# A change to a kernel

A Trainium2 kernel in raw Bass for eight cores. Each change is traced through the code before it is run; then its result is given, and at the end why.

## The inputs

From the reference program:

~~~python
D_MODEL = 1024
BATCH = 16
SEQ = 2048
DEPTH = 1
HEAD_DIM = 64
ATTN_GROUPS = ((128, 1), (512, 4), (2048, 16))
ATTN_WIDTH = 3 * D_MODEL // 4
N_ATTN_HEADS = ATTN_WIDTH // HEAD_DIM
HEADS_PER_GROUP = N_ATTN_HEADS // len(ATTN_GROUPS)
ATTN_OUT_WIDTH = HEADS_PER_GROUP * HEAD_DIM
FOURIER_WIDTH = D_MODEL // 4
FOURIER_GROUPS = 4
FOURIER_GROUP_DIM = FOURIER_WIDTH // FOURIER_GROUPS
ROPE_THETA = 500000.0
ROPE_DIM = HEAD_DIM // 4
MEM_LEN = 256
CROSS_HEADS = 4
CROSS_HEAD_DIM = D_MODEL // CROSS_HEADS
D_FF = 4 * D_MODEL
QUERY_BLOCK = 64
EPS = 1e-6
IN_WIDTH = FOURIER_WIDTH + 3 * ATTN_WIDTH + 2 * D_MODEL
NEG_BIG = -1e30
kernel_name = 'hybrid_fourier_dilated_encoder_block'
def setup_inputs(seed: int = 0) -> dict:
    key = jax.random.key(seed)
    ks = jax.random.split(key, 20)
    f32 = jnp.float32
    def nrm(k, shape, fan_in):
        return jax.random.normal(k, shape, f32) * (fan_in ** -0.5)
    def gain(k, shape):
        return 1.0 + 0.01 * jax.random.normal(k, shape, f32)
    return {
        'x': jax.random.normal(ks[0], (BATCH, SEQ, D_MODEL), f32),
        'mem': jax.random.normal(ks[1], (BATCH, MEM_LEN, D_MODEL), f32),
        'norm_mix': gain(ks[2], (DEPTH, D_MODEL)),
        'w_in': nrm(ks[3], (DEPTH, D_MODEL, IN_WIDTH), D_MODEL),
        'fourier_mix': nrm(ks[4], (DEPTH, FOURIER_GROUPS, FOURIER_GROUP_DIM, FOURIER_GROUP_DIM), FOURIER_GROUP_DIM),
        'w_fourier_branch': nrm(ks[5], (DEPTH, FOURIER_WIDTH, D_MODEL), FOURIER_WIDTH),
        'w_attn_branch': nrm(ks[6], (DEPTH, ATTN_OUT_WIDTH, D_MODEL), ATTN_OUT_WIDTH),
        'w_mix_out': nrm(ks[7], (DEPTH, D_MODEL, D_MODEL), D_MODEL),
        'norm_cross': gain(ks[8], (DEPTH, D_MODEL)),
        'norm_mem': gain(ks[9], (DEPTH, D_MODEL)),
        'w_cq': nrm(ks[10], (DEPTH, D_MODEL, D_MODEL), D_MODEL),
        'w_ckv': nrm(ks[11], (DEPTH, D_MODEL, 2 * D_MODEL), D_MODEL),
        'w_co': nrm(ks[12], (DEPTH, D_MODEL, D_MODEL), D_MODEL),
        'norm_mlp': gain(ks[13], (DEPTH, D_MODEL)),
        'w_up': nrm(ks[14], (DEPTH, D_MODEL, D_FF), D_MODEL),
        'w_down': nrm(ks[15], (DEPTH, D_FF, D_MODEL), D_FF),
        'norm_final': gain(ks[16], (D_MODEL,)),
    }
~~~

## The kernel

This version passes the check below. Parts that the changes do not touch are left out, as marked.

~~~python
import contextlib
import numpy as np
import ml_dtypes
import concourse.bass as bass
import concourse.mybir as mybir
from concourse.bass_utils import run_bass_kernel_spmd
F32 = mybir.dt.float32
BF16 = mybir.dt.bfloat16
AF = mybir.ActivationFunctionType
ALU = mybir.AluOpType
S = 2048
D = 1024
# ... lines 13 to 19 left out
        self.sem = sem
        self.values = values.setdefault(name, {})
        self.n = 0
    def one(self, key):
        self.n += 1
        self.values[key] = self.n
        return 1
# ... lines 27 to 30 left out
    def at(self, key):
        return self.values.get(key, 1)
# ... lines 33 to 36 left out
    def wait_ge(self, sem, value):
        if self.past.get(sem.num, 0) < value:
            self.past[sem.num] = value
            self.e.wait_ge(sem, value)
class Banks:
# ... lines 42 to 45 left out
    def take(self, b, edge, key):
        before = self.ends[b]
        self.ends[b] = (edge, key)
        self.bank[edge.name, key] = b
        return before
    def ring(self, edge, key, lo=0):
        b = lo + self.n[lo] % (8 - lo)
        self.n[lo] += 1
        return b, self.take(b, edge, key)
    def of(self, edge, key):
        return self.bank.get((edge.name, key), 0)
# ... lines 57 to 65 left out
        before = self.ends.get(self.order[i - self.n], self.none) if i >= self.n else self.none
# ... lines 67 to 71 left out
def host_constants():
# ... lines 73 to 87 left out
    first, last = left & (kp >= 64), right & (kp < 64)
    band = np.abs(kp - q) <= 64
# ... lines 90 to 106 left out
    last = np.zeros((128, 512))
    last[0:1] = table(np.cos, 2 * q, np.array([[512]]))
    rows = [table(np.cos, 2 * q, t), last, table(np.cos, 2 * q + 1, t), -table(np.sin, 2 * q, t), -table(np.sin, 2 * q + 1, t + 1)]
# ... lines 110 to 128 left out
CONST_SPECS = [
# ... lines 130 to 132 left out
    ('ropec', [128, S], BF16), ('ropes', [128, S], BF16), ('alt', [128, 1], BF16),
]
W_SPECS = [
    ('norm_mix', [D]), ('w_in', [D, 4608]), ('fourier_mix', [4, 64, 64]), ('w_fourier_branch', [256, D]),
    ('w_attn_branch', [256, D]), ('w_mix_out', [D, D]), ('norm_cross', [D]), ('norm_mem', [D]),
    ('w_cq', [D, D]), ('w_ckv', [D, 2 * D]), ('w_co', [D, D]), ('norm_mlp', [D]),
    ('w_up', [D, 4 * D]), ('w_down', [4 * D, D]), ('norm_final', [D]),
# ... lines 140 to 185 stand in the diff
    dr = {}
    dr['x'] = nc.dram_tensor("x", [nseq, S, D], F32, kind="ExternalInput").ap()
    dr['mem'] = nc.dram_tensor("mem", [nseq, 256, D], F32, kind="ExternalInput").ap()
    for name, shp in W_SPECS:
        dr[name] = nc.dram_tensor(name, shp, F32, kind="ExternalInput").ap()
    for name, shp, dt in CONST_SPECS:
        dr[name] = nc.dram_tensor(name, shp, dt, kind="ExternalInput").ap()
    out_d = nc.dram_tensor("out", [nseq, S, D], F32, kind="ExternalOutput").ap()
    sizes = [('const', 2816), ('memnT', 2048), ('wring', NSLOT * 4096), ('hT', 8 * 2048), ('temps', 4096),
             ('yfT', 2 * 2048), ('ya', 4 * 2048), ('X', 16 * 1024 * 2), ('U', 15360)]
    off, total = {}, 0
    for name, n in sizes:
        off[name] = total
        total += n
    with contextlib.ExitStack() as es:
        A = es.enter_context(nc.sbuf_tensor("arena", [128, total], BF16))
        PSt = es.enter_context(nc.psum_tensor("ps", [128, 8, 512], F32))
# ... lines 203 to 207 left out
        def view(at, size, dt=BF16, pat=None, **kw):
            v = A[:, at:at + size]
            if dt == F32:
                v = v.bitcast(F32)
            return v.rearrange(pat, **kw) if pat else v
        def psf(b):
            return PSt[:, b, :]
# ... lines 215 to 218 left out
        band = view(c0 + 384, 128)
# ... lines 220 to 225 left out
        fmst = view(c0 + 2304, 128, pat="p (j d) -> p j d", j=2)
        fm32 = view(c0 + 2432, 256, F32, pat="p (j d) -> p j d", j=2)
        altc = view(c0 + 2688, 2)[:, 0:1]
        memnT = view(off['memnT'], 2048, pat="p (c m) -> p c m", c=8)
        wslots = [view(off['wring'] + i * 4096, 4096, pat="p (a b) -> p a b", a=8) for i in range(NSLOT)]
        hT = view(off['hT'], 8 * 2048, pat="p (c t) -> p c t", c=8)
        xn = [view(off['temps'] + i * 1024, 1024) for i in range(4)]
        yfT = view(off['yfT'], 2 * 2048, pat="p (c t) -> p c t", c=2)
        yaT = view(off['ya'], 4096, pat="p (c t) -> p c t", c=2)
        ropec = view(off['ya'], 2048)
        ropes = view(off['ya'] + 2048, 2048)
# ... lines 237 to 243 stand in the diff
        X0, U0 = off['X'], off['U']
        xres = view(X0, 16 * 2048, F32, pat="p (n d) -> p n d", n=16)
        xin = [[view(o + i * 2048, 2048, F32) for i in range(4)] for o in (X0 + 8192, off['ya'])]
        memst = [view(off['yfT'] + i * 2048, 2048, F32) for i in range(2)]
        u32 = view(X0, 8192, F32, pat="p (c t) -> p c t", c=2)
        Z = view(X0, 17 * 256, pat="p (n z) -> p n z", n=17)
        even = view(X0 + 8192, 4 * 1032, F32, pat="p (c t) -> p c t", c=2)
        odd = view(X0 + 8192 + 4128, 4 * 1032, F32, pat="p (c t) -> p c t", c=2)
        FB = X0 + 16448
        dftm = view(X0 + 20800, 16 * 512, pat="p (n q) -> p n q", n=16)
# ... lines 254 to 258 left out
        acc = view(X0, 16384, F32, pat="p (h t) -> p h t", h=4)
        sets = [U0, X0 + 16384]
        qT = [view(o, 4096, pat="p (c t) -> p c t", c=2) for o in sets]
        kT = [view(o + 4096, 4352, pat="p (c t) -> p c t", c=2) for o in sets]
        vA = [view(o + 8448, 6528, pat="p (n c e) -> p n c e", n=17, c=2) for o in sets]
# ... lines 264 to 299 left out
        cos_put, sinr_put, qk_put = edge('cos_put'), edge('sinr_put'), edge('qk_put')
        pads_put, v_mm, v_put = edge('pads_put'), edge('v_mm'), edge('v_put')
        s_mm, p_exp, o_mm = edge('s_mm'), edge('p_exp'), edge('o_mm')
        p_mask = {'dve': edge('p_mask_dve'), 'pool': edge('p_mask_pool')}
        o_put = [edge('o_put_act'), edge('o_put_dve'), edge('o_put_dve')]
        den_ln, den_put, ya_put = edge('den_ln'), edge('den_put'), edge('ya_put')
        gate_mm = [edge('gate_mm%d' % i) for i in range(4)]
        tanh_put, branch_put, merged_put = edge('tanh_put'), edge('branch_put'), edge('merged_put')
        mix_mm, x1_put = edge('mix_mm'), edge('x1_put')
        k_mm, k_put, vt_mm, vt_put = edge('k_mm'), edge('k_put'), edge('vt_mm'), edge('vt_put')
# ... lines 310 to 314 left out
        ps = Banks(values, none)
        wp = Pieces(NSLOT, values, ('never', None))
        pe, act, dve, pool, sp = Queue(nc.tensor), Queue(nc.scalar), Queue(nc.vector), Queue(nc.gpsimd), Queue(nc.sync)
        def mm(out, lhsT, rhs, start, stop, shared=False):
            if shared:
                return pe.e.matmul(out, lhsT, rhs, start=start, stop=stop, skip_group_check=True)
# ... lines 321 to 326 stand in the diff
            if which == 'fin':
                return nseq * 50 + s * 16 + t
            return s * 50 + {'x': 0, 'mem': 16, 'cross': 18, 'mlp': 34}[which] + t
        def stat_column(n):
# ... lines 331 to 347 left out
        def pe_channels():
            for i in (4, 5, 6):
                pe.wait_ge(const_in[i].sem, const_in[i].at(0))
            for j in range(2):
                pe.wait_ge(fm_cast.sem, fm_cast.at(j))
                for t, bd in enumerate((bdcos, bdsin)):
# ... lines 354 to 356 left out
                    mm(psf(b)[:, 0:64], bd, fmst[:, j, :], True, True).then_inc(wz_mm.sem, wz_mm.one((j, t)))
# ... lines 358 to 368 left out
        def pe_dft(s):
            pe.wait_ge(wz_put.sem, wz_put.at((1, 1, 1)))
            pe.wait_ge(folds.sem, folds.at((s, 'last')))
# ... lines 372 to 391 left out
            for j in range(2):
                for par, (cos_part, sin_part) in enumerate(((range(0, 5), range(9, 13)), (range(5, 9), range(13, 17)))):
                    for part, put in ((sin_part, sin_put), (cos_part, yf_put)):
# ... lines 395 to 400 left out
                        m.then_inc(dft_read.sem, dft_read.one((s, j, par, put is yf_put)))
        def pe_project(s, g, n, lo):
            w, c, tg = qk_item(g, n)
            i = slot((s, w, g))
            pe.wait_ge(w_in[i].sem, w_in[i].at((s, w, g)))
            b, (e, k) = ps.ring(cos_put, (s, g, n), lo)
            pe.wait_ge(e.sem, e.at(k))
            for dc in range(8):
                m = mm(psf(b), wslots[i][:, dc, c * 128:(c + 1) * 128], hT[:, dc, tg * 512:(tg + 1) * 512], dc == 0, dc == 7)
            m.then_inc(qk_mm.sem, qk_mm.one((s, g, n)))
            wp.end((s, w, g), qk_mm, (s, g, n))
        def pe_permute(s, g, n, lo):
            pe.wait_ge(const_in[2].sem, const_in[2].at(0))
            b, (e, k) = ps.ring(sinr_put, (s, g, n), lo)
            pe.wait_ge(e.sem, e.at(k))
            pe.wait_ge(qb_put.sem, qb_put.at((s, g, n)))
            mm(psf(b), perm, cast_of(s, g, n), True, True).then_inc(perm_mm.sem, perm_mm.one((s, g, n)))
        def pe_values(s, g, t, lo):
            i = slot((s, 'v', g))
# ... lines 420 to 428 stand in the diff
            if s == 0:
                for t in range(4):
                    pe_turn(s, 'x', t)
            for tg in range(NTG):
                pe_u(s, tg)
                for i in range(4):
                    n = tg * 4 + i
                    pe_project(s, 0, n, 0)
                    if n > 0:
# ... lines 438 to 444 stand in the diff
                if t == 0:
                    pe_permute(s, 0, 15, 0)
                if s == 0 and t in (12, 13):
# ... lines 448 to 505 stand in the diff
            m.then_inc(k_mm.sem, k_mm.one((s, fc)))
            wp.end(key, k_mm, (s, fc))
        def pe_memory_value(s, fc):
# ... lines 509 to 515 stand in the diff
            m.then_inc(vt_mm.sem, vt_mm.one((s, fc)))
            wp.end(key, vt_mm, (s, fc))
        def pe_key_weights(s, n):
            half, h, pair = n // 8, n // 2 % 4, n % 2
# ... lines 520 to 522 left out
            b, (e, k) = ps.ring(kw_put, (s, n))
            pe.wait_ge(e.sem, e.at(k))
            pe.wait_ge(k_put.sem, k_put.at((s, 2 * h + 1)))
# ... lines 526 to 531 left out
        def pe_value_weights(s, n):
# ... lines 533 to 538 left out
            pe.wait_ge(vt_put.sem, vt_put.at((s, 2 * h + 1)))
# ... lines 540 to 543 left out
        def pe_gates(s):
# ... lines 545 to 548 left out
            for half in range(2):
                for tg in range(NTG):
                    cols = slice(tg * 512, (tg + 1) * 512)
                    for mc in range(half * 4, half * 4 + 4):
                        part = slice((mc % 4) * 128, (mc % 4 + 1) * 128)
                        for which, name in enumerate('fa'):
# ... lines 555 to 566 stand in the diff
                            m = mm(psf(b), wfb[:, j, mc * 128:(mc + 1) * 128], yfT[:, j, cols], j == 0, j == 1)
                        m.then_inc(gate_mm[2].sem, gate_mm[2].one((s, tg, mc)))
                        b, (e, k) = ps.ring(branch_put, (s, tg, mc, 1))
                        pe.wait_ge(e.sem, e.at(k))
                        pe.wait_ge(ya_put.sem, ya_put.at((s, tg, 1, 1)))
                        for c in range(2):
                            m = mm(psf(b), wab[:, c, mc * 128:(mc + 1) * 128], yaT[:, c, cols], c == 0, c == 1)
                        m.then_inc(gate_mm[3].sem, gate_mm[3].one((s, tg, mc)))
# ... lines 575 to 692 left out
        def staged_free(queue, s, t):
            k = out_sent[t % 2].values
            queue.wait_ge(out_sent[t % 2].sem, k.get((s, t - 2), k.get((s - 1, t + 14), 0)))
        def act_mean(n, xt, out):
# ... lines 697 to 699 left out
            act.e.activation(out=ST[:, 64 + c:65 + c], in_=ST[:, c:c + 1], func=AF.Identity, scale=1.0 / D, bias=negh[:, 1:2]).then_inc(mean_put.sem, mean_put.one(n))
# ... lines 701 to 714 left out
        def act_u(s, tg):
# ... lines 716 to 718 left out
            for j in range(2):
                act.wait_ge(u_mm.sem, u_mm.at((s, tg, j)))
                act.e.activation(out=u32[:, j, tg * 512:(tg + 1) * 512], in_=psf(ps.of(u_put, (s, tg, j))), func=AF.Copy).then_inc(u_put.sem, u_put.one((s, tg, j)))
        def act_dft(s):
            for n in range(1, 9, 2):
                act.wait_ge(z_mm.sem, z_mm.at((s, n)))
                act.e.activation(out=Z[:, 2 * n:2 * n + 2, :], in_=psf(ps.of(z_put[0], (s, n))), func=AF.Copy).then_inc(z_put[0].sem, z_put[0].one((s, n)))
            act.wait_ge(mid_mm.sem, mid_mm.at(s))
            b = ps.of(mid_put, (s, 1))
            for j in range(2):
                act.e.activation(out=yfT[:, j, 1024:1025], in_=psf(b)[:, j:j + 1], func=AF.Copy).then_inc(mid_put.sem, mid_put.one((s, j)))
            for j in range(2):
                for par in range(2):
                    act.wait_ge(dft_read.sem, dft_read.at((s, j, par, False)))
                    if j > 0:
                        act.wait_ge(yf_put.sem, yf_put.at((s, j - 1, par, 1)))
                    act.e.activation(out=tmpB[par], in_=psf(ps.of(sin_put, (s, j, par))), func=AF.Copy).then_inc(sin_put.sem, sin_put.one((s, j, par)))
        def act_project(s, g, n):
            act.wait_ge(qk_mm.sem, qk_mm.at((s, g, n)))
            if n >= 2:
                act.wait_ge(perm_mm.sem, perm_mm.at((s, g, n - 2)))
            act.e.activation(out=cast_of(s, g, n), in_=psf(ps.of(cos_put, (s, g, n))), func=AF.Copy).then_inc(qb_put.sem, qb_put.one((s, g, n)))
# ... lines 741 to 751 stand in the diff
                    act_stats_x(s, t)
            for tg in range(NTG):
                if s == 0 and tg < 3:
                    for i in range(4):
                        act_stats_x(s, tg * 4 + 4 + i)
                act_u(s, tg)
                for i in range(4):
                    act_project(s, 0, tg * 4 + i)
# ... lines 760 to 803 stand in the diff
                act.e.activation(out=rden[c][64:128, :], in_=acc[0:64, 2 * c + 1, cols], func=AF.Ln).then_inc(den_ln.sem, den_ln.one((s, tg, c, 1)))
                act.wait_ge(den_ln.sem, den_ln.at((s, tg, c, 1)))
                act.e.activation(out=rden[c], in_=rden[c], func=AF.Exp, scale=-1.0).then_inc(den_put.sem, den_put.one((s, tg, c)))
        def act_gates(s):
            act_inverse(s, 0)
            for n, (tg, mc) in enumerate(GATE_BLOCKS):
                for which in range(2):
                    act.wait_ge(gate_mm[which].sem, gate_mm[which].at((s, tg, mc)))
                    if n > 0:
                        act.wait_ge(branch_put.sem, branch_put.at((s, *GATE_BLOCKS[n - 1], which)))
                    act.e.activation(out=gt[which], in_=psf(ps.of(tanh_put, (s, tg, mc, which))), func=AF.Tanh, scale=0.5).then_inc(tanh_put.sem, tanh_put.one((s, tg, mc, which)))
                if mc == 1 and tg < 3:
                    act_inverse(s, tg + 1)
        def act_stats_of(s, which, tg, put, last):
            for tt in range(4):
                act.wait_ge(put.sem, put.at(last(tt)))
                act_stats(norm_index(s, which, tg * 4 + tt), xres[:, tg * 4 + tt, :])
        def act_mix(s, tg):
            for tt in range(4):
                t = tg * 4 + tt
                for j in range(2):
                    if tg < 2:
# ... lines 826 to 828 left out
                        src = psf(ps.of(kw_put, (s, n))).rearrange("p (c m) -> p c m", c=2)
                        act.e.activation(out=KW[half][:, 2 * pair:2 * pair + 2, h * 256:(h + 1) * 256], in_=src, func=AF.Copy).then_inc(kw_put.sem, kw_put.one((s, n)))
                    else:
# ... lines 832 to 834 left out
                        act.e.activation(out=VW[mt][:, h, half * 512:(half + 1) * 512], in_=psf(ps.of(vw_put, (s, n))), func=AF.Copy).then_inc(vw_put.sem, vw_put.one((s, n)))
                act.wait_ge(x1_put.sem, x1_put.at((s, tg, tt, 1)))
                act_stats(norm_index(s, 'cross', t), xres[:, t, :])
        def act_cross_scores(s, tg):
            for h in range(4):
                for mt in range(2):
# ... lines 841 to 843 left out
                    act.e.activation(out=PTc[tg % 2][:, 2 * h + mt, :], in_=psf(ps.of(cp_put, (s, tg, h, mt))), func=AF.Exp, scale=1.0 / 16.0).then_inc(cp_put.sem, cp_put.one((s, tg, h, mt)))
                if h > 0:
                    act_cross_inverse(s, tg, h - 1)
        def act_cross_inverse(s, tg, h):
            act.wait_ge(cd_mm.sem, cd_mm.at((s, tg, h)))
            if tg * 4 + h > 1:
                act.wait_ge(pn_put.sem, pn_put.at((s, *divmod(tg * 4 + h - 2, 4))))
            act.e.activation(out=rdc[h % 2], in_=psf(ps.of(cd_ln, (s, tg, h))), func=AF.Ln).then_inc(cd_ln.sem, cd_ln.one((s, tg, h)))
            act.wait_ge(cd_ln.sem, cd_ln.at((s, tg, h)))
            act.e.activation(out=rdc[h % 2], in_=rdc[h % 2], func=AF.Exp, scale=-1.0).then_inc(cd_put.sem, cd_put.one((s, tg, h)))
# ... lines 854 to 919 left out
        def dve_channels():
            dve.wait_ge(setup_done.sem, setup_done.at('wz'))
            for j in range(2):
                for t in range(2):
                    dve.wait_ge(wz_mm.sem, wz_mm.at((j, t)))
                    b = ps.bank.get(('wz', j, t), 0)
                    for g in range(2):
                        rows = slice(g * 64, (g + 1) * 64)
# ... lines 928 to 947 left out
            dve.e.tensor_tensor(SO[:, :, 0:511], fwd, back, ALU.add).then_inc(folds.sem, folds.one((s, 'last')))
        def dve_dft(s):
# ... lines 950 to 954 left out
            for j in range(2):
                for par in range(2):
# ... lines 957 to 961 left out
                    dst = yfT[:, j, 2046 + par:1024:-2]
                    dve.e.tensor_tensor(dst, c[:, i0:512], tmpB[par][:, i0:512], ALU.subtract).then_inc(yf_put.sem, yf_put.one((s, j, par, 1)))
        def dve_cos(s, g, n):
            tg = qk_item(g, n)[2]
            cols = slice(tg * 512, (tg + 1) * 512)
            dve.wait_ge(rope_in[0].sem, rope_in[0].at(s))
            dve.wait_ge(qb_put.sem, qb_put.at((s, g, n)))
            if n >= 2:
                dve.wait_ge(qk_put.sem, qk_put.at((s, g, n - 2)))
            elif g > 0:
                dve.wait_ge(qk_put.sem, qk_put.at((s, g - 1, 14 + n)))
            dve.e.tensor_tensor(rt[2 * (n % 2)], psf(ps.of(cos_put, (s, g, n))), ropec[:, cols], ALU.mult).then_inc(cos_put.sem, cos_put.one((s, g, n)))
        def dve_sin(s, g, n):
            tg = qk_item(g, n)[2]
            cols = slice(tg * 512, (tg + 1) * 512)
            dve.wait_ge(rope_in[1].sem, rope_in[1].at(s))
            dve.wait_ge(perm_mm.sem, perm_mm.at((s, g, n)))
            dve.e.tensor_tensor(rt[2 * (n % 2) + 1], psf(ps.of(sinr_put, (s, g, n))), ropes[:, cols], ALU.mult).then_inc(sinr_put.sem, sinr_put.one((s, g, n)))
# ... lines 980 to 985 left out
        def dve_first_group(s):
# ... lines 987 to 1003 left out
            dve_sin(s, 0, 15)
# ... lines 1005 to 1007 left out
            if s == 0:
                dve_channels()
                for t in range(2):
                    dve_scale_mem(s, t)
                for t in range(2):
# ... lines 1013 to 1058 stand in the diff
                dve.wait_ge(den_put.sem, den_put.at((s, tg, c)))
                for par in range(2):
                    rows = slice(par * 64, par * 64 + 64)
                    dve.e.tensor_tensor(yaT[rows, c, cols], acc[rows, 2 * c + par, cols], rden[c][rows, :], ALU.mult).then_inc(ya_put.sem, ya_put.one((s, tg, c, par)))
        def dve_gates(s):
            dve_divide(s, 0)
            for n, (tg, mc) in enumerate(GATE_BLOCKS):
                for which in range(2):
                    dve.wait_ge(tanh_put.sem, tanh_put.at((s, tg, mc, which)))
                    dve.wait_ge(gate_mm[2 + which].sem, gate_mm[2 + which].at((s, tg, mc)))
# ... lines 1069 to 1071 left out
                    dve.e.scalar_tensor_tensor(gt[2 + which], gt[which], 1.0, psf(b), ALU.add, ALU.mult).then_inc(branch_put.sem, branch_put.one((s, tg, mc, which)))
                if mc == 1 and tg < 3:
                    dve_divide(s, tg + 1)
        def dve_mix(s, tg):
            for tt in range(4):
                t = tg * 4 + tt
                dve.wait_ge(xr_in[t].sem, xr_in[t].at(s))
                for nh in range(2):
                    dve.wait_ge(mix_mm.sem, mix_mm.at((s, tg, tt, nh)))
                    o = xres[:, t, nh * 512:(nh + 1) * 512]
                    dve.e.scalar_tensor_tensor(o, psf(ps.of(x1_put, (s, tg, tt, nh))), 0.5, o, ALU.mult, ALU.add).then_inc(x1_put.sem, x1_put.one((s, tg, tt, nh)))
# ... lines 1083 to 1088 left out
        def dve_cross_divide(s, tg, h):
            dve.wait_ge(cd_put.sem, cd_put.at((s, tg, h)))
            p = PTc[tg % 2][:, 2 * h:2 * h + 2, :]
            dve.e.tensor_tensor(p, p, rdc[h % 2].unsqueeze(1).to_broadcast([128, 2, 512]), ALU.mult).then_inc(pn_put.sem, pn_put.one((s, tg, h)))
        def dve_cross_out(s, tg):
            for tt in range(4):
                t = tg * 4 + tt
                for nh in range(2):
                    dve.wait_ge(co_mm.sem, co_mm.at((s, tg, tt, nh)))
                    o = xres[:, t, nh * 512:(nh + 1) * 512]
                    dve.e.tensor_tensor(o, psf(ps.of(x2_put, (s, tg, tt, nh))), o, ALU.add).then_inc(x2_put.sem, x2_put.one((s, tg, tt, nh)))
# ... lines 1100 to 1147 left out
        def dve_final(s, t):
# ... lines 1149 to 1152 left out
            dve.e.scalar_tensor_tensor(ostage[t % 2], xres[:, t, :], ST[:, 128 + c:129 + c], gfin, ALU.mult, ALU.mult).then_inc(out_put.sem, out_put.one((s, t)))
# ... lines 1154 to 1171 left out
        def piece(key, src):
            i, (e, k) = wp.put(key)
            pool.wait_ge(edges[e].sem, edges[e].at(k))
            pool.e.dma_start(out=wslots[i][:, :, 0:src.shape[-1]], in_=src).then_inc(w_in[i].sem, w_in[i].dma(key))
        def columns(name, c, n):
            return dr[name][:, c:c + n].rearrange("(k p) j -> p k j", p=128)
        def gate_piece(s, name, half):
            base = 2560 if name == 'f' else 3584
            piece((s, 'g' + name, half), columns('w_in', base + half * 512, 512))
# ... lines 1181 to 1184 left out
        def pool_rope(s, g, n):
            dil = DILATIONS[g]
            w, c, tg = qk_item(g, n)
            dst = qT[g % 2][:, c, :] if w == 'q' else kT[g % 2][:, c, 64:2112]
            nj = 512 // dil
            o = dst.rearrange("p (r j) -> p r j", r=dil)[:, :, tg * nj:(tg + 1) * nj]
            i1 = rt[2 * (n % 2)].rearrange("p (j r) -> p r j", r=dil)
            i2 = rt[2 * (n % 2) + 1].rearrange("p (j r) -> p r j", r=dil)
            pool.wait_ge(sinr_put.sem, sinr_put.at((s, g, n)))
            pool.e.tensor_tensor(o, i1, i2, ALU.add).then_inc(qk_put.sem, qk_put.one((s, g, n)))
        def pool_pads(s, i):
            pool.e.memset(kT[i][:, :, 0:64], 0.0).then_inc(pads_put.sem, pads_put.one((s, i, 0)))
            pool.e.memset(kT[i][:, :, 2112:2176], 0.0).then_inc(pads_put.sem, pads_put.one((s, i, 1)))
            pool.e.memset(vA[i][:, 0:17:16, :, :], 0.0).then_inc(pads_put.sem, pads_put.one((s, i, 3)))
# ... lines 1199 to 1232 stand in the diff
                    pool.wait_ge(branch_put.sem, branch_put.at((s, tg, mc, 1)))
                    pool.e.tensor_tensor(merged[tg][:, mc, :], gt[2], gt[3], ALU.add).then_inc(merged_put.sem, merged_put.one((s, tg, mc)))
        def pool_mlp(s):
            def up(p, tg):
                for fc in range(8):
                    n = (p * 4 + tg) * 8 + fc
                    pool.wait_ge(relu_put.sem, relu_put.at((s, p, tg, fc)))
                    pool.e.tensor_tensor(a2T[tg % 2][:, fc, :], rl[n % 2], rl[n % 2], ALU.mult).then_inc(a2_put.sem, a2_put.one((s, p, tg, fc)))
# ... lines 1241 to 1427 left out
~~~

## The check

Each version is built for the chip and then run in the instruction-level simulator with its race detector on. The run must end, and the outputs must be finite and agree with the reference within bounds. A version can fail by a data race, a semaphore race, a deadlock, NaN or inf, wrong values, a read of memory that it has not written, or a refusal by the build. The simulator fills memory that was never written with NaN and refuses most reads of bytes that still belong to an earlier tile.

## Change 1, to the kernel above

~~~diff
--- before.py
+++ after.py
@@ -140,46 +140,40 @@
 ]
 GAINS = {'norm_mix': 0, 'norm_cross': 1, 'norm_mem': 2, 'norm_mlp': 3}
 DILATIONS = (1, 4, 16)
-def visits_of(g):
+def steps_of(g):
     out = []
-    if g == 2:
-        for c in range(2):
-            for i in range(4):
-                for par in range(2):
-                    parts = [(4 * i + j, 4 * i + j, 1, j * 128) for j in range(4)]
-                    out.append(dict(c=c, par=par, i=i, parts=parts, first=True, last=True, job=len(out), mask=None))
-        return out
     for c in range(2):
         for i in range(4):
-            for par in range(2):
-                job = len(out) // 2
-                edge_mask = 1024 if g == 1 else (0, 256, 256, 512)[i]
-                outer = [(4 * i, 4 * i, 1, 0), (4 * i + 1, 4 * i, 2, 128), (4 * i + 4, 4 * i + 3, 1, 384)]
-                inner = [(4 * i + 2, 4 * i + 1, 2, 0), (4 * i + 3, 4 * i + 2, 2, 256)]
-                out.append(dict(c=c, par=par, i=i, parts=outer, first=True, last=False, job=job, mask=edge_mask))
-                out.append(dict(c=c, par=par, i=i, parts=inner, first=False, last=True, job=job, mask=128))
+            job = c * 4 + i
+            if g == 2:
+                parts = [(4 * i + j, 4 * i + j, 1, j * 128) for j in range(4)]
+                out.append(dict(c=c, i=i, parts=parts, first=True, last=True, job=job, mask=None))
+                continue
+            edge_mask = 1024 if g == 1 else (0, 256, 256, 512)[i]
+            outer = [(4 * i, 4 * i, 1, 0), (4 * i + 1, 4 * i, 2, 128), (4 * i + 4, 4 * i + 3, 1, 384)]
+            inner = [(4 * i + 2, 4 * i + 1, 2, 0), (4 * i + 3, 4 * i + 2, 2, 256)]
+            out.append(dict(c=c, i=i, parts=outer, first=True, last=False, job=job, mask=edge_mask))
+            out.append(dict(c=c, i=i, parts=inner, first=False, last=True, job=job, mask=128))
     return out
 def key_tiles_of(g):
     dil = DILATIONS[g]
     L = S // dil
     if g == 2:
-        return [[(r, dil, 128, 0)] for r in range(dil)]
+        return [([(r, dil, 128)], [(r, slice(0, 128))]) for r in range(dil)]
+    def run(a):
+        r, j = divmod(a, L)
+        return r + dil * j
     out = []
-    for t in range(17):
-        lo, hi = 128 * t - 64, 128 * t + 64
-        tile = []
-        for a, b in ((lo, lo + 64), (lo + 64, hi)):
-            if 0 <= a < S:
-                r, j = divmod(a, L)
-                tile.append((r + dil * j, dil, 64, a - lo))
-        if len(tile) == 2 and tile[0][0] + 64 * dil == tile[1][0]:
-            tile = [(tile[0][0], dil, 128, 0)]
-        out.append(tile)
+    for t in range(1, 16):
+        a, b = run(128 * t - 64), run(128 * t)
+        runs = [(a, dil, 128)] if b == a + 64 * dil else [(a, dil, 64), (b, dil, 64)]
+        out.append((runs, [(t, slice(0, 128))]))
+    out.append(([(run(S - 64), dil, 64), (0, dil, 64)], [(16, slice(0, 64)), (0, slice(64, 128))]))
     return out
-VISITS = [visits_of(g) for g in range(3)]
+STEPS = [steps_of(g) for g in range(3)]
+ALL_STEPS = [(g, n) for g in range(3) for n in range(len(STEPS[g]))]
 KEY_TILES = [key_tiles_of(g) for g in range(3)]
 GATE_BLOCKS = [(tg, mc) for half in range(2) for tg in range(NTG) for mc in range(half * 4, half * 4 + 4)]
-LAG = 2
 NSLOT = 5
 def emit(nseq, values):
     nc = bass.Bass("TRN2", target_bir_lowering=False)
@@ -237,7 +231,7 @@
         rt = [view(off['ya'] + 4096 + i * 1024, 1024, F32) for i in range(4)]
         KT = view(off['ya'] + 4096, 2048, pat="p (c m) -> p c m", c=8)
         VT = view(off['ya'] + 6144, 2048, pat="p (c m) -> p c m", c=8)
-        PT = [view(off['temps'] + i * 512, 512) for i in range(4)]
+        PT = [view(off['temps'] + i * 1024, 1024, pat="p (h q) -> p h q", h=2) for i in range(2)]
         qb = [[view(o + i * 512, 512) for i in range(2)] for o in (off['X'] + 29504, off['temps'] + 2048)]
         mask1 = view(off['temps'] + 3072, 512)
         rden = [view(off['temps'] + 2048 + i * 1024, 1024, F32) for i in range(2)]
@@ -321,6 +315,11 @@
             return pe.e.matmul(out, lhsT, rhs, start=start, stop=stop)
         def slot(key):
             return wp.slot.get(key, 0)
+        def weights_of(g, n):
+            return PT[ALL_STEPS.index((g, n)) % 2]
+        def step_before(g, n, k=1):
+            i = ALL_STEPS.index((g, n)) - k
+            return ALL_STEPS[i] if i >= 0 else None
         def masker(g, n):
             return 'pool' if g == 2 or g == 1 and n % 2 == 1 else 'dve'
         def norm_index(s, which, t):
@@ -420,9 +419,11 @@
             pe.wait_ge(w_in[i].sem, w_in[i].at((s, 'v', g)))
             b, (e, k) = ps.ring(v_put, (s, g, t), lo)
             pe.wait_ge(e.sem, e.at(k))
-            for at, step, count, row in KEY_TILES[g][t]:
-                for dc in range(8):
-                    m = mm(PSt[row:row + count, b, 0:256], hT[:, dc, bass.ds(at, count, step=step)], wslots[i][:, dc, 0:256], dc == 0, dc == 7, count < 128)
+            runs = KEY_TILES[g][t][0]
+            for dc in range(8):
+                for r, (at, step, count) in enumerate(runs):
+                    out = PSt[r * 64:r * 64 + count, b, 0:256]
+                    m = mm(out, hT[:, dc, bass.ds(at, count, step=step)], wslots[i][:, dc, 0:256], dc == 0, dc == 7, len(runs) > 1)
             m.then_inc(v_mm.sem, v_mm.one((s, g, t)))
             wp.end((s, 'v', g), v_mm, (s, g, t))
         def pe_first_group(s):
@@ -438,7 +439,7 @@
                         pe_permute(s, 0, n - 1, 0)
                     if s == 0 and tg < 3:
                         pe_turn(s, 'x', n + 4)
-            for t in range(17):
+            for t in range(16):
                 pe_values(s, 0, t, 0)
                 if s == 0 and t == 3:
                     pe_channels()
@@ -448,58 +449,61 @@
                     pe_turn(s, 'mem', t - 12)
             pe_dft(s)
         def pe_scores(s, g, n):
-            v = VISITS[g][n]
-            b = n % 2
-            e, k = ps.take(b, p_exp, (s, g, n))
-            pe.wait_ge(e.sem, e.at(k))
+            v = STEPS[g][n]
+            for par in range(2):
+                e, k = ps.take(par, p_exp, (s, g, n))
+                pe.wait_ge(e.sem, e.at(k))
+            pe.wait_ge(pads_put.sem, pads_put.at((s, g % 2)))
             pe.wait_ge(qk_put.sem, qk_put.at((s, g, 11 if g > 0 and v['c'] == 0 else 15)))
-            rows = slice(v['par'] * 64, v['par'] * 64 + 64)
             for t, blk, nb, col in v['parts']:
                 at = t * 128 + (64 if g == 2 else 0)
-                m = mm(psf(b)[:, col:col + nb * 128], kT[g % 2][rows, v['c'], at:at + 128], qT[g % 2][rows, v['c'], blk * 128:(blk + nb) * 128],
-                       col == 0, col + nb * 128 == 512, True)
-            m.then_inc(s_mm.sem, s_mm.one((s, g, n)))
+                for par in range(2):
+                    rows = slice(par * 64, par * 64 + 64)
+                    m = mm(psf(par)[:, col:col + nb * 128], kT[g % 2][rows, v['c'], at:at + 128], qT[g % 2][rows, v['c'], blk * 128:(blk + nb) * 128],
+                           col == 0, col + nb * 128 == 512, True)
+                    if col + nb * 128 == 512:
+                        m.then_inc(s_mm.sem, s_mm.one((s, g, n, par)))
         def pe_weigh(s, g, n):
-            v = VISITS[g][n]
-            b = 2 + v['job'] % 2
-            if v['first']:
-                e, k = ps.take(b, o_put[g], (s, g, v['job']))
-                pe.wait_ge(e.sem, e.at(k))
-            pe.wait_ge(v_put.sem, v_put.at((s, g, len(KEY_TILES[g]) - 1)))
+            v = STEPS[g][n]
+            pe.wait_ge(v_put.sem, v_put.at((s, g, 15)))
             masked = p_mask[masker(g, n)]
             pe.wait_ge(masked.sem, masked.at((s, g, n)))
             last = v['parts'][-1]
-            for part in v['parts']:
-                t, blk, nb, col = part
-                o = (blk - 4 * v['i']) * 128
-                m = mm(psf(b)[:, o:o + nb * 128], vA[g % 2][:, t, v['c'], v['par'] * 64:v['par'] * 64 + 128], PT[n % 4][:, col:col + nb * 128],
-                       v['first'] and col == 0, v['last'] and part == last, True)
-            m.then_inc(o_mm.sem, o_mm.one((s, g, n)))
+            for par in range(2):
+                b = 2 + par + (2 * (n % 2) if g == 2 else 0)
+                if v['first']:
+                    e, k = ps.take(b, o_put[g], (s, g, v['job'], par))
+                    pe.wait_ge(e.sem, e.at(k))
+                for part in v['parts']:
+                    t, blk, nb, col = part
+                    o = (blk - 4 * v['i']) * 128
+                    m = mm(psf(b)[:, o:o + nb * 128], vA[g % 2][:, t, v['c'], par * 64:par * 64 + 128], weights_of(g, n)[:, par, col:col + nb * 128],
+                           v['first'] and col == 0, v['last'] and part == last, True)
+                m.then_inc(o_mm.sem, o_mm.one((s, g, n, par)))
         def pe_attend(s, g):
-            nv = len(VISITS[g])
-            pe.wait_ge(pads_put.sem, pads_put.at((s, g % 2)))
-            for n in range(nv):
+            for n in range(len(STEPS[g])):
+                ahead = step_before(g, n)
                 pe_scores(s, g, n)
-                if g < 2 and n % 2 == 0:
-                    pe_project(s, g + 1, n // 2, 4)
-                elif g < 2:
-                    pe_values(s, g + 1, n // 2, 4)
-                    if n == 31 and g == 0:
-                        pe_values(s, g + 1, 16, 4)
-                    pe_permute(s, g + 1, n // 2, 4)
-                elif n < 8:
-                    pe_memory_key(s, n)
+                if g < 2:
+                    pe_project(s, g + 1, n, 4)
+                elif n < 4:
+                    pe_memory_key(s, 2 * n)
                 else:
-                    pe_memory_value(s, n - 8)
-                if n >= LAG:
-                    pe_weigh(s, g, n - LAG)
-            for n in range(nv - LAG, nv):
-                pe_weigh(s, g, n)
+                    pe_memory_value(s, 2 * n - 8)
+                if ahead:
+                    pe_weigh(s, *ahead)
+                if g < 2:
+                    pe_values(s, g + 1, n, 4)
+                    pe_permute(s, g + 1, n, 4)
+                elif n < 4:
+                    pe_memory_key(s, 2 * n + 1)
+                else:
+                    pe_memory_value(s, 2 * n - 7)
         def pe_memory_key(s, fc):
             key = (s, 'ck', fc // 4)
             i = slot(key)
             pe.wait_ge(w_in[i].sem, w_in[i].at(key))
-            b, (e, k) = ps.ring(k_put, (s, fc), 4)
+            b, (e, k) = ps.ring(k_put, (s, fc), 6)
             pe.wait_ge(e.sem, e.at(k))
             for dc in range(8):
                 m = mm(psf(b)[:, 0:256], wslots[i][:, dc, (fc % 4) * 128:(fc % 4 + 1) * 128], memnT[:, dc, :], dc == 0, dc == 7)
@@ -509,7 +513,7 @@
             key = (s, 'cv', fc // 4)
             i = slot(key)
             pe.wait_ge(w_in[i].sem, w_in[i].at(key))
-            b, (e, k) = ps.ring(vt_put, (s, fc), 4)
+            b, (e, k) = ps.ring(vt_put, (s, fc), 6)
             pe.wait_ge(e.sem, e.at(k))
             for dc in range(8):
                 m = mm(psf(b)[:, 0:256], wslots[i][:, dc, (fc % 4) * 128:(fc % 4 + 1) * 128], memnT[:, dc, :], dc == 0, dc == 7)
@@ -555,12 +559,14 @@
                             key = (s, 'g' + name, half)
                             i = slot(key)
                             pe.wait_ge(w_in[i].sem, w_in[i].at(key))
-                            b, (e, k) = ps.ring(tanh_put, (s, tg, mc, which))
+                            b, (e, k) = ps.ring(tanh_put, (s, tg, mc, which), 6 if (tg, mc) == (0, 0) else 0)
                             pe.wait_ge(e.sem, e.at(k))
                             for dc in range(8):
                                 m = mm(psf(b), wslots[i][:, dc, part], hT[:, dc, cols], dc == 0, dc == 7)
                             m.then_inc(gate_mm[which].sem, gate_mm[which].one((s, tg, mc)))
                             wp.end(key, gate_mm[which], (s, tg, mc))
+                            if (tg, mc, which) == (0, 0, 0):
+                                pe_weigh(s, *ALL_STEPS[-1])
                         b, (e, k) = ps.ring(branch_put, (s, tg, mc, 0))
                         pe.wait_ge(e.sem, e.at(k))
                         for j in range(2):
@@ -741,11 +747,10 @@
         def act_values(s, g, t):
             act.wait_ge(pads_put.sem, pads_put.at((s, g % 2)))
             act.wait_ge(v_mm.sem, v_mm.at((s, g, t)))
-            runs = KEY_TILES[g][t]
-            rows = slice(runs[0][3], runs[-1][3] + runs[-1][2])
-            i = PSt[rows, ps.of(v_put, (s, g, t)), 0:256].rearrange("p (c h e) -> p c h e", c=2, h=2)
-            o = vA[g % 2][rows, t, :, :].rearrange("p c (h e) -> p c h e", e=64)[:, :, 0:3:2, :]
-            act.e.activation(out=o, in_=i, func=AF.Copy).then_inc(v_put.sem, v_put.one((s, g, t)))
+            for tile, rows in KEY_TILES[g][t][1]:
+                i = PSt[rows, ps.of(v_put, (s, g, t)), 0:256].rearrange("p (c h e) -> p c h e", c=2, h=2)
+                o = vA[g % 2][rows, tile, :, :].rearrange("p c (h e) -> p c h e", e=64)[:, :, 0:3:2, :]
+                act.e.activation(out=o, in_=i, func=AF.Copy).then_inc(v_put.sem, v_put.one((s, g, t)))
         def act_first_group(s):
             if s == 0:
                 for t in range(4):
@@ -760,44 +765,45 @@
             if s == 0:
                 for t in range(2):
                     act_stats_mem(s, t)
-            for t in range(17):
+            for t in range(16):
                 act_values(s, 0, t)
             act_dft(s)
         def act_collect(s, n):
-            v = VISITS[0][n]
-            if v['last']:
-                act.wait_ge(o_mm.sem, o_mm.at((s, 0, n)))
-                key = (s, 0, v['job'])
-                dst = acc[:, 2 * v['c'] + v['par'], v['i'] * 512:(v['i'] + 1) * 512]
+            v = STEPS[0][n]
+            for par in range(2 if v['last'] else 0):
+                act.wait_ge(o_mm.sem, o_mm.at((s, 0, n, par)))
+                key = (s, 0, v['job'], par)
+                dst = acc[:, 2 * v['c'] + par, v['i'] * 512:(v['i'] + 1) * 512]
                 act.e.activation(out=dst, in_=psf(ps.of(o_put[0], key)), func=AF.Copy).then_inc(o_put[0].sem, o_put[0].one(key))
+        def act_memory(s, n):
+            act.wait_ge(qk_put.sem, qk_put.at((s, 2, 15)))
+            if n < 8:
+                act.wait_ge(k_mm.sem, k_mm.at((s, n)))
+                act.e.activation(out=KT[:, n, :], in_=psf(ps.of(k_put, (s, n)))[:, 0:256], func=AF.Copy).then_inc(k_put.sem, k_put.one((s, n)))
+            else:
+                act.wait_ge(vt_mm.sem, vt_mm.at((s, n - 8)))
+                act.e.activation(out=VT[:, n - 8, :], in_=psf(ps.of(vt_put, (s, n - 8)))[:, 0:256], func=AF.Copy).then_inc(vt_put.sem, vt_put.one((s, n - 8)))
         def act_attend(s, g):
-            nv = len(VISITS[g])
-            for n in range(nv):
-                if g == 0 and n >= LAG + 1:
-                    act_collect(s, n - LAG - 1)
-                act.wait_ge(s_mm.sem, s_mm.at((s, g, n)))
-                if n >= 4:
-                    act.wait_ge(o_mm.sem, o_mm.at((s, g, n - 4)))
-                act.e.activation(out=PT[n % 4], in_=psf(ps.of(p_exp, (s, g, n))), func=AF.Exp, scale=0.125).then_inc(p_exp.sem, p_exp.one((s, g, n)))
-                if g < 2 and n % 2 == 0:
-                    act_project(s, g + 1, n // 2)
-                elif g < 2:
-                    act_values(s, g + 1, n // 2)
-                    if n == 31 and g == 0:
-                        act_values(s, g + 1, 16)
-                elif n < 8:
-                    act.wait_ge(k_mm.sem, k_mm.at((s, n)))
-                    act.e.activation(out=KT[:, n, :], in_=psf(ps.of(k_put, (s, n)))[:, 0:256], func=AF.Copy).then_inc(k_put.sem, k_put.one((s, n)))
+            for n in range(len(STEPS[g])):
+                ahead, reader = step_before(g, n), step_before(g, n, 2)
+                act.wait_ge(s_mm.sem, s_mm.at((s, g, n, 1)))
+                if reader:
+                    act.wait_ge(o_mm.sem, o_mm.at((s, *reader, 1)))
+                act.e.activation(out=weights_of(g, n), in_=PSt[:, 0:2, :], func=AF.Exp, scale=0.125).then_inc(p_exp.sem, p_exp.one((s, g, n)))
+                if g < 2:
+                    act_project(s, g + 1, n)
                 else:
-                    act.wait_ge(vt_mm.sem, vt_mm.at((s, n - 8)))
-                    act.e.activation(out=VT[:, n - 8, :], in_=psf(ps.of(vt_put, (s, n - 8)))[:, 0:256], func=AF.Copy).then_inc(vt_put.sem, vt_put.one((s, n - 8)))
-            if g == 0:
-                for n in range(nv - LAG - 1, nv):
-                    act_collect(s, n)
+                    act_memory(s, 2 * n)
+                if ahead and ahead[0] == 0:
+                    act_collect(s, ahead[1])
+                if g < 2:
+                    act_values(s, g + 1, n)
+                else:
+                    act_memory(s, 2 * n + 1)
         def act_inverse(s, tg):
             cols = slice(tg * 512, (tg + 1) * 512)
             for c in range(2):
-                act.wait_ge(o_put[2].sem, o_put[2].at((s, 2, 8 * c + 7)))
+                act.wait_ge(o_put[2].sem, o_put[2].at((s, 2, 4 * c + 3, 1)))
                 if tg > 0:
                     act.wait_ge(ya_put.sem, ya_put.at((s, tg - 1, c, 1)))
                 act.e.activation(out=rden[c][0:64, :], in_=acc[64:128, 2 * c, cols], func=AF.Ln).then_inc(den_ln.sem, den_ln.one((s, tg, c, 0)))
@@ -1013,46 +1019,43 @@
                     dve_turned_mem(s, t)
             dve_dft(s)
         def masked(queue, s, g, n):
-            v = VISITS[g][n]
+            v = STEPS[g][n]
             queue.wait_ge(p_exp.sem, p_exp.at((s, g, n)))
-            p = PT[n % 4]
+            p = weights_of(g, n)
             if g == 2:
-                p = p.rearrange("p (j q) -> p j q", j=4)
-                return queue.e.tensor_tensor(p, p, band.unsqueeze(1).to_broadcast([128, 4, 128]), ALU.mult)
+                p = p.rearrange("p h (j q) -> p (h j) q", j=4)
+                return queue.e.tensor_tensor(p, p, band.unsqueeze(1).to_broadcast([128, 8, 128]), ALU.mult)
             queue.wait_ge(mask_in[0].sem, mask_in[0].at(s))
             queue.wait_ge(mask_in[1].sem, mask_in[1].at(s))
             mk = mask1 if v['mask'] == 1024 else mask0[:, v['mask']:v['mask'] + 512]
-            return queue.e.tensor_tensor(p, p, mk, ALU.mult)
+            return queue.e.tensor_tensor(p, p, mk.unsqueeze(1).to_broadcast([128, 2, 512]), ALU.mult)
         def dve_collect(s, g, n):
-            v = VISITS[g][n]
-            if not v['last']:
-                return
-            dve.wait_ge(o_mm.sem, o_mm.at((s, g, n)))
-            key = (s, g, v['job'])
-            src = psf(ps.of(o_put[g], key))
-            dst = acc[:, 2 * v['c'] + v['par'], :]
-            if g == 1:
-                dst = dst[:, bass.ds(v['i'], 512, step=4)]
-            else:
-                src = src.rearrange("p (j q) -> p j q", j=4)
-                dst = dst.rearrange("p (q r) -> p r q", r=16)[:, 4 * v['i']:4 * v['i'] + 4, :]
-            dve.e.tensor_tensor(dst, src, dst, ALU.add).then_inc(o_put[g].sem, o_put[g].one(key))
+            v = STEPS[g][n]
+            for par in range(2 if v['last'] else 0):
+                dve.wait_ge(o_put[g - 1].sem, o_put[g - 1].at((s, g - 1, 7, 1)))
+                dve.wait_ge(o_mm.sem, o_mm.at((s, g, n, par)))
+                key = (s, g, v['job'], par)
+                src = psf(ps.of(o_put[g], key))
+                dst = acc[:, 2 * v['c'] + par, :]
+                if g == 1:
+                    dst = dst[:, bass.ds(v['i'], 512, step=4)]
+                else:
+                    src = src.rearrange("p (j q) -> p j q", j=4)
+                    dst = dst.rearrange("p (q r) -> p r q", r=16)[:, 4 * v['i']:4 * v['i'] + 4, :]
+                dve.e.tensor_tensor(dst, src, dst, ALU.add).then_inc(o_put[g].sem, o_put[g].one(key))
         def dve_attend(s, g):
-            nv = len(VISITS[g])
-            if g > 0:
-                dve.wait_ge(o_put[g - 1].sem, o_put[g - 1].at((s, g - 1, 15)))
-            for n in range(nv):
+            for n in range(len(STEPS[g])):
+                ahead = step_before(g, n)
                 if masker(g, n) == 'dve':
                     masked(dve, s, g, n).then_inc(p_mask['dve'].sem, p_mask['dve'].one((s, g, n)))
-                if g > 0 and n >= LAG + 1:
-                    dve_collect(s, g, n - LAG - 1)
-                if g < 2 and n % 2 == 0:
-                    dve_cos(s, g + 1, n // 2)
-                elif g < 2:
-                    dve_sin(s, g + 1, n // 2)
-            if g > 0:
-                for n in range(nv - LAG - 1, nv):
-                    dve_collect(s, g, n)
+                if g < 2:
+                    dve_cos(s, g + 1, n)
+                if ahead and ahead[0] > 0:
+                    dve_collect(s, *ahead)
+                if g < 2:
+                    dve_sin(s, g + 1, n)
+            if g == 2:
+                dve_collect(s, *ALL_STEPS[-1])
         def dve_divide(s, tg):
             cols = slice(tg * 512, (tg + 1) * 512)
             for c in range(2):
@@ -1199,34 +1202,35 @@
             pool.wait_ge(pads_put.sem, pads_put.at((s, i, 3)))
             pool.e.memset(vA[i][:, :, :, 64:128], 1.0).then_inc(pads_put.sem, pads_put.one((s, i)))
         def pool_attend(s, g):
-            nv = len(VISITS[g])
             if g == 0:
                 piece((s, 'q', 2), columns('w_in', 256 + 2 * 256, 256))
                 piece((s, 'k', 2), columns('w_in', 1024 + 2 * 256, 256))
             if g == 1:
                 piece((s, 'ck', 0), columns('w_ckv', 0, 512))
                 piece((s, 'ck', 1), columns('w_ckv', 512, 512))
-            for n in range(nv):
+            for n in range(len(STEPS[g])):
+                if g < 2 and n > 0:
+                    pool_rope(s, g + 1, n - 1)
                 if masker(g, n) == 'pool':
                     masked(pool, s, g, n).then_inc(p_mask['pool'].sem, p_mask['pool'].one((s, g, n)))
-                if g < 2 and n % 2 == 1:
-                    pool_rope(s, g + 1, n // 2)
-                if (g, n) == (0, 19):
+                if (g, n) == (0, 9):
                     piece((s, 'v', 2), columns('w_in', 1792 + 2 * 256, 256))
-                if (g, n) == (1, 19):
+                if (g, n) == (1, 9):
                     piece((s, 'cv', 0), columns('w_ckv', 1024, 512))
-                if (g, n) == (2, 1):
+                if (g, n) == (2, 0):
                     piece((s, 'cv', 1), columns('w_ckv', 1536, 512))
                     gate_piece(s, 'f', 0)
-                    pool.wait_ge(o_mm.sem, o_mm.at((s, 1, 31)))
+                    pool.wait_ge(o_mm.sem, o_mm.at((s, 1, 15, 1)))
                     pool.e.dma_start(out=wfb, in_=dr['w_fourier_branch'].rearrange("(k p) j -> p k j", p=128)).then_inc(wfb_in.sem, wfb_in.dma(s))
                     pool.e.dma_start(out=wab, in_=dr['w_attn_branch'].rearrange("(k p) j -> p k j", p=128)).then_inc(wab_in.sem, wab_in.dma(s))
+                if (g, n) == (2, 2):
+                    gate_piece(s, 'a', 0)
+                if (g, n) == (2, 4):
+                    gate_piece(s, 'f', 1)
                 if (g, n) == (2, 6):
-                    gate_piece(s, 'a', 0)
-                if (g, n) == (2, 10):
-                    gate_piece(s, 'f', 1)
-                if (g, n) == (2, 14):
                     gate_piece(s, 'a', 1)
+            if g < 2:
+                pool_rope(s, g + 1, 15)
         def pool_gates(s, half):
             for tg in range(NTG):
                 for mc in range(half * 4, half * 4 + 4):
~~~

### Trace

1. Hunks in order.
 - `steps_of`: one step covers both `par`; 16, 16 and 8 steps. Index tables only.
 - `key_tiles_of`: 16 value jobs; job 15 feeds tiles 16 and 0.
 - `PT`: two [2,512] buffers in `temps`. `weights_of` and `step_before` are new.
 - `pe_values`: the two runs interleave over `dc` in one bank. 17 calls become 16.
 - `pe_scores`/`pe_weigh`/`pe_attend`: banks 0,1 for scores; 2,3 (and 4,5 on odd steps of g=2) for outputs; lag 1 across groups. The memory ring has `lo`=6.
 - `pe_gates`: the first two tanh banks use ring 6; the last weigh is inside.
 - ACT: two-row-range values, 2-bank Exp, `act_memory`, new `act_inverse` key.
 - DVE: broadcast masks, collect per `par`, moved `o_put` wait.
 - Pool: rope one step late, pieces at new step numbers.

2. Value tiles. Can a row be missing? For g=1, t=4: `run(448)`=1792, `run(512)`=1, so two 64-runs go to rows 0-63 and 64-127 of tile 4. Job 15: `run(1984)`=3+4*448=1795, last row 1795+252=2047, in range; rows 0:64 go to tile 16. Start 0 fills rows 64:128 of tile 0. The other halves are the pads memset in `vA[i][:, 0:17:16]`, and `act_values` waits `pads_put`. For g=2, 16 full tiles. `one` called twice under (s,g,15) leaves the later count, so `v_put.at((s, g, 15))` covers both copies. Closed.

3. Interleaved groups in one bank. Does the second `dc == 0` start clear the first run's bits? The runs write partitions 0-63 and 64-127. The Trainium skill's PSUM page makes the zero region the bank times the written quadrants, and allows different column tiles in one bank. Quadrants 0,1 and 2,3 are disjoint. Both use all 128 contraction rows, so there is one row tile. Closed.

4. Scores. `par` 0 reads rows 0:64 into bank 0, `par` 1 reads rows 64:128 into bank 1. Different row tiles of one tiling mode may not write one bank and quadrant at once; here they never share a bank. Outer parts: columns 0-127, 128-383, 384-511; the start falls on column 0, the rest find cleared bits and overwrite. The increment is on `col + nb * 128 == 512`, once per `par`; inner (256,+256) and g=2 (384,+128) also reach 512. Exp waits `s_mm` of `par` 1, the later matmul, and matmuls complete in order. It reads `PSt[:, 0:2, :]`, [128,2,512], into a same-shaped buffer. Both banks' next `take` waits that `p_exp`. Closed.

5. PT reuse. Group lengths 16,16,8 keep parity continuous. Exp at global step k writes buffer k%2 and waits `o_mm` of `par` 1 of step k-2, across groups too: (1,0) waits (0,14), weighed during PE step (0,15). The mask of k-2 precedes that weigh. Size is 2*1024=2048, as before, ending where `qb` starts. Closed.

6. Weigh accumulation. Job 0: outer writes 0-127 with start, 0-255, 384-511; inner writes 128-383, 256-511. Every column gets its two terms, and only one start occurs per bank per job. The two `par` use banks 2 and 3. Job k's first weigh waits `o_put` of job k-1, collected in step 2k (by ACT for g=0, by DVE for g=1) before PE's step 2k+1 needs it. For g=2, step n=7 uses banks 4,5; `take` waits whatever ring 4 left there. `ps.of` keys carry g, job and par. Closed.

7. Does the PE, ACT, DVE, Pool cycle turn?
 - PE step n: scores(n) needs exp(n-1); weigh(n-1) needs mask(n-1); permute(n) needs `qb_put`(n), issued by ACT before its collect(n-1).
 - ACT: exp(n) needs weigh(n-2), in PE step n-1; collect(n-1) needs weigh(n-1), which PE issues before values(n). ACT then takes values(n).
 - DVE: mask(n), cos(n) needs `qk_put`(n-2), which Pool issues in its step n-1; collect(n-1), sin(n).
 - Pool at (1,5): rope(2,4) needs sin(2,4) in DVE step 4, which follows collect(1,3), needing weigh(1,3) in PE step 4; its mask came in Pool step 3. Then mask(1,5), needed in PE step 6.
 - Ring 4: step 0 takes 4,5,6; step 1 takes 7,4,5; bank 4 at V1 waits cos(0). At step n the oldest wait is on step n-1 or n-2.
No cycle.

8. Group boundaries. weigh(0,15) reads vA[0] in PE step (1,0), and values(2,0) will overwrite it. PE issues weigh first, and `act_values` waits the later `v_mm`. The last g=0 scores precede project(2,0), so rope into qT[0]/kT[0] is behind them. Rope(2,15) is at the end of Pool's g=1; `act_memory` overwrites `rt` only after `qk_put.at((s, 2, 15))`. Closed.

9. Collect into `acc`. DVE's first add to g=0 data, collect(1,1), waits `o_put[0]` (s,0,7,1), which ACT puts in its step (1,0), so it is reached. g=2 waits (s,1,7,1), put by DVE at (2,0) before its first g=2 collect at (2,1). `act_inverse` waits job 4c+3, `par` 1; jobs are c*4+i, so heads of c are complete. Closed.

10. Weight slots. With five slots a piece waits for the one five earlier. (2,2) 'ga'0 waits 'ck'0, last used by key 3 in PE step 1. (2,4) 'gf'1 waits 'ck'1, key 7, step 3. (2,6) 'ga'1 waits 'cv'0, value 3, step 5. (2,0) 'gf'0 waits 'v'2, last used (1,15). `o_mm.at((s, 1, 15, 1))` is met in PE step (2,0), whose weigh needs Pool's earlier mask(1,15). This count takes the piece order as printed in the calls; the list itself is left out.

11. Gates. ACT's inverse(0) needs weigh(2,7), now after the first gate matmuls. Could that be circular? The first tanh bank is 6 (16 memory uses, even), held by a `vt_put` that ACT makes before `act_gates`. The 'gf'0 piece is already loaded. weigh(2,7) uses 4,5, held by step 5's `o_put`, collected in DVE step 6. The last DVE collect follows. `gt` is written only after inverse(0), so an overlap with PT would be safe. Lines 545 to 548, which might add a wait, are left out.

12. Memory ring. Key 2n takes bank 6 and waits ACT's memory 2n-2 from step n-1; 2n+1 takes bank 7 similarly. No bank meets 4,5. The start of `self.n` for 6 is in lines 42 to 45, left out.

13. Masks. `mk.unsqueeze(1)` broadcast gives [128,2,512]; `(h j)` merges since 4*128=512, giving [128,8,128]. All operands are SBUF, so Pool is legal. `mask0`/`mask1` waits stay. Closed.

14. DVE `rt` and ACT `qb` reuse. g=2, n=0 casts into the buffer read by permute(1,14), in PE step (0,14), before scores(1,0), whose `s_mm` ACT has waited. `dve_cos` keeps its `qk_put` (g-1,14+n) wait. Closed.

15. Weighing. No fault follows from printed lines. The riskiest new access is the Exp over banks 0 and 1 into a two-deep PT, closed by `act.wait_ge(o_mm.sem, o_mm.at((s, *reader, 1)))` and the two `take` waits. Residual risk lies in omitted lines that could name old keys, since `at` falls back to 1. The forecast is a pass.

Verdict before the run: it passes the check (chance of passing: 86 in 100).

### Result

The version passed the check. It also gave the right result on a Trainium2 chip.

## Why change 1 passed

A near version failed with a data race:

~~~text
RaceCondition: Single-core race (core 0)
WRITE(arena) without proper synchronization with prior op READ(arena) which is Pool instruction #101, but this WRITE is only synchronized with Pool instructions through #99.
Prior Instruction I-19535 :  PL TensorTensor out=[dt.bfloat16@arena_set+97280:[[106240, 128], [128, 16], [1, 32]]] in=[dt.float32@arena_set+27008:[[53120, 128], [1, 16], [16, 32]], dt.float32@arena_set+27520:[[53120, 128], [1, 16], [16, 32]]] op=AluOpType.add  update:S[qk_put]++1
[cut]
~~~

From that version to this one:

~~~diff
--- before.py
+++ after.py
@@ -560,5 +560,5 @@
                             i = slot(key)
                             pe.wait_ge(w_in[i].sem, w_in[i].at(key))
-                            b, (e, k) = ps.ring(tanh_put, (s, tg, mc, which))
+                            b, (e, k) = ps.ring(tanh_put, (s, tg, mc, which), 6 if (tg, mc) == (0, 0) else 0)
                             pe.wait_ge(e.sem, e.at(k))
                             for dc in range(8):
@@ -777,4 +777,5 @@
                 act.e.activation(out=dst, in_=psf(ps.of(o_put[0], key)), func=AF.Copy).then_inc(o_put[0].sem, o_put[0].one(key))
         def act_memory(s, n):
+            act.wait_ge(qk_put.sem, qk_put.at((s, 2, 15)))
             if n < 8:
                 act.wait_ge(k_mm.sem, k_mm.at((s, n)))
~~~

The near version raced because `KT` lies on the scratch that rope still reads. `KT` starts at `off['ya'] + 4096` and spans 2048 bf16, exactly `rt[0]` and `rt[1]`. The sizes put that start at 54016 bf16, or 27008 in fp32 units. The near version's message names both inputs, 27008 and 27520, so the reader is an even-numbered g=2 `pool_rope`, likely n=14. The write is likely the first `KT` copy in `act_memory`.

`pool_rope(s, g + 1, n - 1)` now trails by a step, while `act_memory(s, 0)` comes right after the (2,0) Exp. That Exp waits for scores which, for `c` 0, wait only for `qk_put` 11, and for `o_mm` of (1,14). Pool's order near the end is mask(1,13), rope(2,13), rope(2,14), which fits "#99" known and "#101" not. `k_mm` does not cover rope(2,14).

The added `act.wait_ge(qk_put.sem, qk_put.at((s, 2, 15)))` puts every copy after the last rope, and so after the last `rt` read. No cycle arises: Pool issues that rope at the end of its g=1 loop, before any g=2 mask. The rule comes from the message: a write must be synchronized with the prior Pool read of the same bytes.

The trace in hindsight. The forecast was right. Step 8 decided it: it names rope(2,15) at the end of Pool's g=1 and the `qk_put.at((s, 2, 15))` wait before `act_memory` overwrites `rt`, which is what the near version's race turns on. Step 15 ranks the Exp over banks 0 and 1 as riskiest, but the near run broke at the `KT` copy instead. Step 6 has one false clause: it says that for g=2, step n=7, `take` waits whatever ring 4 left in banks 4 and 5. That holds for n=1, the first odd step; by n=7 those banks are held by step 5's `o_put`, as step 11 says. The slip does not change the verdict. Step 14 rests on `cast_of`, step 12 on the start of `self.n`, step 11 on lines 545 to 548 and step 10 on the left-out parts of the piece order. The pass settles those doubts for the simulator, and the stated chip result was right as well.

To carry over. When a change delays the last reader of a scratch buffer, list each view laid over the same bytes and check that its first writer waits on something that covers that reader itself, not just on a matmul whose wait covers earlier items.
